# A change to a kernel

A Trainium2 kernel in Tile for eight cores. Each change is traced through the code before it is run; then its result is given, and at the end why.

## The inputs

From the reference program:

~~~python
D_MODEL = 1024
BATCH = 1
SEQ = 256
DEPTH = 2
N_A_LAYERS = DEPTH // 2
N_B_LAYERS = DEPTH - N_A_LAYERS
D_FF = 2816
A_HEADS = 8
A_KEY_DIM = 128
A_VAL_DIM = D_MODEL // A_HEADS
A_FORGET_DIM = A_HEADS * A_KEY_DIM
A_VAL_WIDTH = A_HEADS * A_VAL_DIM
A_IN_WIDTH = 2 * A_FORGET_DIM + 2 * A_VAL_WIDTH
A_CHUNK = 64
B_WINDOWS = (128, 512, 2048)
B_DILATIONS = (1, 4, 16)
B_GROUPS = 3
B_HEADS = 16
B_HEAD_DIM = D_MODEL // B_HEADS
B_QKV_WIDTH = B_GROUPS * B_HEADS * B_HEAD_DIM
B_BLOCK = 128
NUM_BUCKETS = 32
MAX_DISTANCE = 2048
EPS = 1e-6
kernel_name = 'yoco_hgrn2_dilated_macaron'
_drawn_inputs = setup_float32
def setup_float32(seed: int = 0) -> dict:
    key = jax.random.key(0)
    ks = jax.random.split(key, 16)
    def dense(k, shape, fan_in):
        return jax.random.normal(k, shape, jnp.float32) * fan_in ** -0.5
    def gain(k, shape):
        return 1.0 + 0.1 * jax.random.normal(k, shape, jnp.float32)
    return {
        'x': jax.random.normal(ks[0], (BATCH, SEQ, D_MODEL), jnp.float32),
        'norm_gain': gain(ks[1], (DEPTH, 3, D_MODEL)),
        'ffn_w_in': dense(ks[2], (DEPTH, 2, D_MODEL, 2 * D_FF), D_MODEL),
        'ffn_w_out': dense(ks[3], (DEPTH, 2, D_FF, D_MODEL), D_FF),
        'a_w_in': dense(ks[4], (N_A_LAYERS, D_MODEL, A_IN_WIDTH), D_MODEL),
        'a_lb_logits': 0.5 * jax.random.normal(ks[5], (N_A_LAYERS + 1, A_FORGET_DIM), jnp.float32),
        'a_out_gain': gain(ks[6], (N_A_LAYERS, A_VAL_DIM)),
        'a_w_out': dense(ks[7], (N_A_LAYERS, A_VAL_WIDTH, D_MODEL), A_VAL_WIDTH),
        'kv_norm': gain(ks[8], (D_MODEL,)),
        'w_kv': dense(ks[9], (D_MODEL, 2 * B_QKV_WIDTH), D_MODEL),
        'k_gain': gain(ks[10], (B_GROUPS, B_HEAD_DIM)),
        'b_w_q': dense(ks[11], (N_B_LAYERS, D_MODEL, B_QKV_WIDTH), D_MODEL),
        'b_q_gain': gain(ks[12], (N_B_LAYERS, B_GROUPS, B_HEAD_DIM)),
        'b_w_o': dense(ks[13], (N_B_LAYERS, B_HEADS * B_HEAD_DIM, D_MODEL), B_HEADS * B_HEAD_DIM),
        'rel_bias': 0.5 * jax.random.normal(ks[14], (NUM_BUCKETS, B_GROUPS * B_HEADS), jnp.float32),
    }
def setup_float32(seed=0):
    import zlib
    import numpy as np
    out = dict(_drawn_inputs(seed))
    spreads = {}
    factors = {'kv_norm': 2.856, 'k_gain': 3.849, 'b_q_gain': 4.094}
    for name, (base, spread) in spreads.items():
        noise = np.random.default_rng([zlib.crc32(name.encode()), seed]).standard_normal(out[name].shape)
        drawn = base * np.exp(spread * noise) if base else spread * noise
        out[name] = __import__('jax').numpy.asarray(drawn.astype(out[name].dtype))
    for name, factor in factors.items():
        out[name] = (out[name] * factor).astype(out[name].dtype)
    return out
def setup_inputs():
    return {k: jnp.asarray(v).astype(jnp.bfloat16) for k, v in setup_float32(0).items()}
~~~

## The kernel

This version passes the check below. Parts that the changes do not touch are left out, as marked.

~~~python
import math
import numpy as np
import ml_dtypes
import concourse.bass as bass
from concourse import mybir
BF = mybir.dt.bfloat16
HF = mybir.dt.float16
F32 = mybir.dt.float32
U16 = mybir.dt.uint16
AF = mybir.ActivationFunctionType
ALU = mybir.AluOpType
AX = mybir.AxisListType
EPS = 1e-6
NEG = -1.0e30
WIN = (128, 512, 2048)
DIL = (1, 4, 16)
SHARD = ("core_a", "core_b", "hbm")
MT = ((0, 128), (128, 128), (256, 96))
def input_shard_spec():
    return {
        "ffn_w_out": (None, None, SHARD, None),
        "a_w_out": (None, None, SHARD),
        "b_w_o": (None, None, SHARD),
    }
def _bucket(dist):
    dist = np.asarray(dist, np.int32)
    large = 16 + (np.log(np.maximum(dist, 1) / 16) / math.log(2048 / 16) * 16).astype(np.int32)
    large = np.minimum(large, 31)
    return np.where(dist < 16, dist, large).astype(np.int32)
def _consts():
    I = np.eye(128, dtype=np.float32)
    blk = np.arange(128) // 64
    s = np.arange(128)
    same = (s[:, None] // 32) == (s[None, :] // 32)
# ... lines 35 to 53 left out
class _Ev:
    def __init__(self, t=None, eng=None):
        self.t, self.eng = t, eng
    def set(self, o):
        self.t, self.eng = o.t, o.eng
class _Order:
    HOP = 0.18
    def __init__(self, slots):
        self.clk = {e: 0.0 for e in ("PE", "DVE", "ACT", "POOL", "SP")}
        self.free_at = {k: [0.0] * n for k, n in slots.items()}
        self.fibers = []
        self.table = "silu"
    def add(self, gen, prio=0.0):
        f = [gen, None, prio]
        self.fibers.append(f)
        self._step(f, None)
    def _step(self, f, val):
        try:
            f[1] = f[0].send(val) if f[1] is not None else next(f[0])
        except StopIteration:
            self.fibers.remove(f)
    def free(self, pool, ev):
        self.free_at[pool].append(ev.t + self.HOP)
    def run(self):
        while self.fibers:
            best = None
            for f in self.fibers:
                eng, dur, deps, pool, tab = (tuple(f[1]) + (None, None))[:5]
                if any(d.t is None for d in deps):
                    continue
                st = self.clk[eng]
                if pool:
                    if not self.free_at[pool]:
                        continue
                    st = max(st, min(self.free_at[pool]))
                for d in deps:
                    st = max(st, d.t + (0.0 if d.eng == eng else self.HOP))
                sw = tab is not None and tab != self.table
                key = st + f[2] + (1.0 if sw else 0.0)
                if best is None or key < best[0] - 1e-9:
                    best = (key, st + (1.3 if sw else 0.0), f, eng, dur, pool, tab)
            assert best is not None, "streams wait for each other"
            _, st, f, eng, dur, pool, tab = best
            if pool:
                self.free_at[pool].remove(min(self.free_at[pool]))
            if tab is not None:
                self.table = tab
            self.clk[eng] = st + dur
            self._step(f, _Ev(st + dur, eng))
def kernel(tc, ins, outs):
    nc = tc.nc
    out = outs[0]
    pe, dve, act, pool_e, sp = nc.tensor, nc.vector, nc.scalar, nc.gpsimd, nc.sync
    ET = mybir.EngineType
    c_main, c_small = _consts()
    t_main = nc.inline_tensor(c_main, name="c_main")
    t_small = nc.inline_tensor(c_small, name="c_small")
    bias_dram = nc.dram_tensor("bias_scratch", (6, 384), BF, kind="Internal")
    S = _Order({"mm": 4, "bg": 1, "red": 2})
    MM = 0.056
    XLAT = 1.45
    with tc.sbuf_pool(name="big", bufs=1) as P, \
            tc.sbuf_pool(name="wts", bufs=3) as PW, \
            tc.psum_pool(name="mm", bufs=4) as Pmm, tc.psum_pool(name="bg", bufs=1) as Pbg, \
            tc.psum_pool(name="red", bufs=2) as Pred, \
            tc.manual_schedule(engines={ET.PE, ET.Activation, ET.DVE, ET.Pool, ET.SP}):
        pid = sp.partition_id()
        o352 = sp.snap(pid * 352)
        o128 = sp.snap(pid * 128)
        o2 = sp.snap(pid * 2)
        early = PW.tile([128, 5632], BF, name="wi")
        xt = early[:, 0:2048].rearrange("p (h d) -> p h d", h=2)
        xs = P.tile([128, 2, 128], BF, name="xs")
        cst = P.tile([128, 7 * 128 + 512], BF, name="cst")
        rows = P.tile([6, 128], BF, name="rows")
        rowsb = P.tile([10, 128], BF, name="rowsb")
        rows0 = P.tile([8, 128], BF, name="rows0")
        csm = P.tile([32, 1152], BF, name="csm")
        oh = csm[:, 0:384]
        mrow = csm[0:6, 384:1152].bitcast(F32)
        rel = P.tile([32, 3, 2], BF, name="rel")
        x2 = ins["x"][0]
        ng = ins["norm_gain"]
        act.dma_start(out=cst[:, 0:128], in_=t_main[:, 0:128])
        sp.dma_start(out=xt[:, 0], in_=x2[0:128, :])
        act.dma_start(out=rows0[:, :], in_=ng[0, 0].rearrange("(k p) -> k p", p=128))
        act.dma_start(out=xt[:, 1], in_=x2[128:256, :])
        WI = {}
        WO = {}
        DEPTH = 3
        chain = []
        def wdma(metered, out, in_):
            i = sp.dma_start(out=out, in_=in_)
            if metered and len(chain) >= DEPTH:
                tc.add_manual_dep(i.ins, chain[-DEPTH].ins.name,
                                  mybir.DependencyInfo(mybir.DependencyClass.Sync, mybir.DependencyReason.DATA),
                                  reason="pace")
            chain.append(i)
        def load_wi(l, j, n, metered=True):
            w = PW.tile([128, 8, 2, 352], BF, name="wi")
            v = ins["ffn_w_in"][l, j].rearrange("(k p) (t f) -> p k t f", p=128, t=2)
            for k in range(0, 8, n):
                for t in range(2 if n > 1 else 1):
                    if n > 1:
                        wdma(metered, w[:, k:k + n, t], v[:, k:k + n, t, bass.ds(o352, 352)])
                    else:
                        wdma(metered, w[:, k], v[:, k, :, bass.ds(o352, 352)])
            WI[l, j] = w
        def load_wo(l, j, metered=True):
            w = PW.tile([128, 3, 1024], BF, name="wo")
            v = ins["ffn_w_out"][l, j]
            wdma(metered, w[:, 0, :], v[0:128])
            wdma(metered, w[:, 1, :], v[128:256])
            wdma(metered, w[0:96, 2, :], v[256:352])
            WO[l, j] = w
# ... lines 169 to 171 left out
        sp.dma_start(out=xs[:], in_=x2.rearrange("(h p) d -> p h d", p=128)[:, :, bass.ds(o128, 128)])
        sp.dma_start(out=rows[:, :], in_=ng.rearrange("a b d -> (a b) d")[:, bass.ds(o128, 128)])
        WA = P.tile([128, 8, 4, 128], BF, name="WA", tag="WA")
        va = ins["a_w_in"][0].rearrange("(k p) (t f) -> p k t f", p=128, t=4)
        for k in range(4):
            wdma(True, WA[:, k], va[:, k, :, bass.ds(o128, 128)])
        sp.dma_start(out=rowsb[0:2, :], in_=ins["a_lb_logits"][:, bass.ds(o128, 128)])
        sp.dma_start(out=rowsb[2:3, :], in_=ins["kv_norm"][bass.ds(o128, 128)].unsqueeze(0))
        for k in range(4, 6):
            wdma(True, WA[:, k], va[:, k, :, bass.ds(o128, 128)])
        sp.dma_start(out=rowsb[3:4, :], in_=ins["a_out_gain"][0].unsqueeze(0))
        sp.dma_start(out=rowsb[4:7, :].rearrange("p (a d) -> p a d", a=2),
                     in_=ins["k_gain"][:, :].unsqueeze(1).to_broadcast([3, 2, 64]))
        for k in range(6, 8):
            wdma(True, WA[:, k], va[:, k, :, bass.ds(o128, 128)])
        sp.dma_start(out=rowsb[7:10, :].rearrange("p (a d) -> p a d", a=2),
                     in_=ins["b_q_gain"][0].unsqueeze(1).to_broadcast([3, 2, 64]))
        WAO = P.tile([128, 8, 128], BF, name="WAO")
        vo = ins["a_w_out"][0].rearrange("(k p) c -> p k c", p=128)
        wdma(True, WAO[:, 0:4], vo[:, 0:4])
        wdma(True, WAO[:, 4:8], vo[:, 4:8])
        sp.dma_start(out=csm[:], in_=t_small[:])
        sp.dma_start(out=rel[:], in_=ins["rel_bias"].rearrange("b (g h) -> b g h", g=3)[:, :, bass.ds(o2, 2)])
        WKV = P.tile([128, 8, 6, 128], BF, name="WKV")
        WQ = P.tile([128, 8, 3, 128], BF, name="WQ", tag="WA")
        WBO = P.tile([128, 8, 128], BF, name="WBO")
        load_wi(0, 1, 2)
        load_wo(0, 1)
        def late_loads():
            sp.dma_start(out=bias_dram[:, :], in_=brow[:])
            load_wi(1, 0, 2)
            load_wo(1, 0)
            src = bass.AP(tensor=bias_dram, offset=0, ap=[[1, 128], [384, 6], [1, 256]])
            sp.dma_start(out=bt[:], in_=src)
            vk = ins["w_kv"].rearrange("(k p) (t f) -> p k t f", p=128, t=6)
            for k in range(8):
                for t in range(2):
                    wdma(True, WKV[:, k, 3 * t:3 * t + 3], vk[:, k, 3 * t:3 * t + 3, bass.ds(o128, 128)])
            vq = ins["b_w_q"][0].rearrange("(k p) (t f) -> p k t f", p=128, t=3)
            for k in range(8):
                wdma(True, WQ[:, k], vq[:, k, :, bass.ds(o128, 128)])
            vb = ins["b_w_o"][0].rearrange("(k p) c -> p k c", p=128)
            wdma(True, WBO[:, 0:4], vb[:, 0:4])
            wdma(True, WBO[:, 4:8], vb[:, 4:8])
            load_wi(1, 1, 2)
            load_wo(1, 1)
        ident = cst[:, 0:128]
        ident_half = cst[:, 128:256]
        flip = cst[:, 256:384]
        ones = cst[:, 384:512]
        tri = cst[:, 768:896].bitcast(U16)
        cmask = cst[:, 896:1408].rearrange("p (c e) -> p c e", c=4)
        ones_mean = P.tile([128, 1], F32, name="ones_mean")
        dve.memset(ones_mean[:], 1.0 / (1024.0 * 16.0))
        guard = P.tile([128, 32], F32, name="guard")
        dve.memset(guard[:], 1e-36)
        vt = P.tile([128, 2, 3, 2, 128], HF, name="vt")
        pool_e.memset(vt[:], 0.0)
        khat = P.tile([128, 3, 256], HF, name="khat")
        qz = [P.tile([128, 2, 3, 128], HF, name=f"qz{h}") for h in range(2)]
        ptm = [P.tile([128, 128], HF, name=f"ptm{h}") for h in range(2)]
        for h in range(2):
            pool_e.memset(qz[h][:], 0.0)
            pool_e.memset(ptm[h][:], 0.0)
        identf = P.tile([128, 128], F32, name="identf")
        dve.tensor_copy(identf[:], ident)
        mhalf = P.tile([128, 1], F32, name="mhalf")
        pool_e.memset(mhalf[:], -0.5)
        def rsq(src, dst):
            pool_e.tensor_tensor(dst, src, mhalf[:], ALU.pow)
        def addeps(src):
            pool_e.tensor_scalar(src, src, EPS, None, ALU.add)
        def newton(a, n, dst, name):
            I32 = mybir.dt.int32
            y = P.tile([128, n], F32, name=f"{name}y")
            u = P.tile([128, n], F32, name=f"{name}u")
            v = P.tile([128, n], F32, name=f"{name}v")
            dve.tensor_scalar(y[:].bitcast(I32), a.bitcast(I32), -0.5, 1597463007.0, ALU.mult, ALU.add)
            for i in range(2):
                o = dst if i == 1 else y[:]
                dve.tensor_mul(u[:], y[:], y[:])
                dve.scalar_tensor_tensor(v[:], u[:], -0.5, a, ALU.mult, ALU.mult)
                dve.scalar_tensor_tensor(o, v[:], 1.5, y[:], ALU.add, ALU.mult)
        NEWT = 1.4
        POW = 0.52
        cols = P.tile([128, 6], F32, name="cols")
        colsb = P.tile([128, 10], F32, name="colsb")
        cols0 = P.tile([128, 8], F32, name="cols0")
        def gcol(i):
            return cols[:, i:i + 1] if i < 6 else colsb[:, 8 - i:9 - i] if i < 7 else colsb[:, 3:4]
        lbp = P.tile([128, 4], F32, name="lbp")
        lbn = P.tile([128, 1], F32, name="lbn")
        qk_gain = P.tile([128, 3], F32, name="qk_gain")
        bt = P.tile([128, 6, 256], BF, name="bt")
        brow = P.tile([6, 384], BF, name="brow")
# ... lines 267 to 269 left out
        ev_colsb = _Ev()
        NS = 40
        recv_tiles = []
        def rt(shape, dt, name):
            t = P.tile(shape, dt, name=name)
            recv_tiles.append(t)
            return t
        RA = {}
        for h in range(2):
            for st in range(4):
                RA["a2a", st, h] = rt([128, 8, 128], HF, f"ra2a{st}{h}")
            for st in range(2):
                RA["o", st, h] = rt([128, 8, 128], HF, f"ro{st}{h}")
            for st in range(5):
                RA["x", st, h] = rt([128, 8, 128], HF, f"rx{st}{h}")
                RA["ss", st, h] = rt([128, 128], F32, f"rss{st}{h}")
            RA["kv", h] = rt([128, 8, 128], HF, f"rkv{h}")
            RA["fin", h] = rt([128, 8, 128], BF, f"rfin{h}")
        with tc.collective(replica_groups=[list(range(8))], shared_outs=[t[:] for t in recv_tiles],
                           sems=NS) as cc:
            sems = iter(cc.sems)
            def bcast(dst, src, **kw):
                s = next(sems)
                inc = cc.remote_dma_broadcast_einops(dst, src, remote_sem=s, **kw)
                cc.wait_inc(s, inc, acquire=[dst])
            def W(name, h, shape, dt, bufs=1):
                return P.tile(shape, dt, name=f"{name}{h}", bufs=bufs)
            class H:
                pass
            HS = [H(), H()]
            E_khat = [_Ev(), _Ev()]
            E_vt = [_Ev(), _Ev()]
            zstate = {}
            E_z = [_Ev(), _Ev()]
            def setup():
                e = yield ("PE", 0.1, [_Ev(11.5, "SP")], "red")
                ptr = Pred.tile([128, 6], BF, name="red")
                pe.transpose(ptr[:], rows[:], ident[0:6, 0:6])
                e = yield ("DVE", 0.1, [e])
                dve.tensor_copy(cols[:], ptr[:])
                S.free("red", e)
                ev_cols.set(e)
                e = yield ("PE", 0.1, [_Ev(21.0, "SP")], "red")
                ptr = Pred.tile([128, 10], BF, name="red")
                pe.transpose(ptr[:], rowsb[:], ident[0:10, 0:10])
                e = yield ("DVE", 0.3, [e])
                dve.tensor_copy(colsb[:], ptr[:])
                S.free("red", e)
                dve.tensor_sub(lbp[:, 0:1], colsb[:, 0:1], colsb[:, 1:2])
                dve.scalar_tensor_tensor(qk_gain[:], colsb[:, 4:7], 0.125, colsb[:, 7:10], ALU.mult, ALU.mult)
                e = yield ("ACT", 0.2, [e])
                act.activation(lbp[:, 1:2], lbp[:, 0:1], AF.Tanh, scale=0.5)
                e = yield ("DVE", 0.4, [e])
                dve.tensor_scalar(lbp[:, 2:3], lbp[:, 1:2], -0.25, 0.25, ALU.mult, ALU.add)
                dve.tensor_scalar(lbp[:, 3:4], lbp[:, 2:3], -1.0, 1.0, ALU.mult, ALU.add)
                dve.tensor_scalar(lbn[:], lbp[:, 2:3], -1.0, None, ALU.mult)
                ev_colsb.set(e)
                e = yield ("PE", 0.2, [_Ev(24.0, "SP")], "bg")
                pb = Pbg.tile([6, 384], F32, name="bg")
                pe.matmul(pb[:], rel[:].rearrange("b g h -> b (g h)"), oh, start=True, stop=True)
                e = yield ("DVE", 0.45, [e])
                dve.tensor_add(brow[:], pb[:], mrow)
                S.free("bg", e)
                e = yield ("SP", 0.5, [e])
                late_loads()
                ev_bt.set(_Ev(45.0, "DVE"))
            def start(h):
                o = HS[h]
                ex = _Ev((2.4, 3.2)[h], "SP")
                ecst = _Ev(3.0, "SP")
                if h == 0:
                    e = yield ("PE", 0.1, [ecst], "red")
                    ptr = Pred.tile([128, 8], BF, name="red")
                    pe.transpose(ptr[:], rows0[:], ident[0:8, 0:8])
                    e = yield ("DVE", 0.1, [e])
                    dve.tensor_copy(cols0[:], ptr[:])
                    S.free("red", e)
                    ev_c0.set(e)
                ec0 = ev_c0
                x0 = P.tile([128, 8, 128], HF, name=f"x0{h}")
                exs = []
                for b in range(2):
                    e = yield ("PE", 0.43, [ex, ecst], "mm")
                    pt = Pmm.tile([128, 4, 128], BF, name="mm")
                    for k in range(4):
                        pe.transpose(pt[:, k], xt[:, h, (4 * b + k) * 128:(4 * b + k + 1) * 128], ident)
                    if b:
                        ea = yield ("ACT", 0.64, [e, ec0])
                        for k in range(4):
                            act.activation(x0[:, 4 + k], pt[:, k], AF.Copy, scale=cols0[:, 4 + k:5 + k])
                    else:
                        ea = yield ("DVE", 0.6, [e, ec0])
                        dve.tensor_mul(x0[:, 0:4], pt[:], cols0[:, 0:4].unsqueeze(2).to_broadcast([128, 4, 128]))
                    S.free("mm", ea)
                    exs.append(ea)
                o.x, o.ex = x0, exs[1] if exs[1].t > exs[0].t else exs[0]
                o.er = _Ev()
                o.erg = _Ev()
                S.add(rstart(h, ex))
            def rstart(h, ex):
                e = yield ("ACT", 1.0, [ex])
                junk = early[:, 2048 + 1024 * h:3072 + 1024 * h]
                ss0 = P.tile([128, 1], F32, name=f"ss0{h}")
                act.activation(junk, xt[:, h], AF.Square, scale=1.0 / 32, accum_out=ss0[:])
                e = yield ("POOL", POW, [e])
                rcs = W("rcss", h, [128, 1], F32)
                addeps(ss0[:])
                rsq(ss0[:], rcs[:])
                e_rc = _Ev(e.t, e.eng)
                e_rc.rcs = rcs
                yield from rbcast(h, e_rc)
            def rbcast(h, e_rc):
                o = HS[h]
                e = yield ("PE", 0.43, [e_rc], "red")
                pr3 = Pred.tile([128, 128], F32, name="red")
                pe.matmul(pr3[:], e_rc.rcs[:].to_broadcast([128, 128]), identf[:], start=True, stop=True)
                e = yield ("ACT", 0.16, [e])
                rb = W("rb", h, [128, 128], F32)
                act.copy(rb[:], pr3[:])
                S.free("red", e)
                o.rb = rb
                o.er.set(e)
            def rchain(h, st, ess, e_rc):
                o = HS[h]
                e = yield ("PE", 0.1, [ess], "red")
                pr2 = Pred.tile([128, 1], F32, name="red")
                pe.matmul(pr2[:], RA["ss", st, h][:], ones_mean[:], start=True, stop=True)
                e = yield ("DVE", 0.07, [e])
                a = W(f"ra{st}", h, [128, 1], F32)
                dve.tensor_scalar(a[:], pr2[:], EPS, None, ALU.add)
                S.free("red", e)
                e = yield ("POOL", POW, [e])
                rcs = W(f"rcs{st}", h, [128, 1], F32)
                rsq(a[:], rcs[:])
                e_rc.a, e_rc.rcs = a, rcs
                e_rc.set(e)
                yield from rbcast(h, e_rc)
            def residual(h):
                o = HS[h]
                exs = _Ev(12.0, "SP")
                e = yield ("PE", 0.1, [exs], "red")
                pt = Pred.tile([128, 128], BF, name="red")
                pe.transpose(pt[:], xs[:, h], ident)
                e = yield ("DVE", 0.2, [e])
                r0 = P.tile([128, 128], F32, name=f"res{h}", bufs=2)
                dve.tensor_copy(r0[:], pt[:])
                S.free("red", e)
                o.resid = r0
                yield from regain(h, 1, e, o.erg)
            def regain(h, gi, e, ev):
                o = HS[h]
                e = yield ("DVE", 0.14, [e, ev_cols])
                rg = W("rg", h, [128, 128], F32)
                dve.tensor_scalar(rg[:], o.resid[:], gcol(gi), None, ALU.mult)
                o.rg = rg
                ev.set(e)
            def post(pr, e, h, st, gi, gnext, kv=False):
                o = HS[h]
                e1 = yield ("DVE", 0.46, [e, o.erg])
                pay = W("pay", h, [128, 128], HF)
                dve.scalar_tensor_tensor(pay[:], pr, gcol(gi), o.rg[:], ALU.mult, ALU.add)
                xnew = P.tile([128, 128], F32, name=f"res{h}", bufs=2)
                dve.tensor_add(xnew[:], pr, o.resid[:])
                S.free("red", e1)
                o.resid = xnew
                eb = yield ("POOL", 0.06, [_Ev(e1.t - 0.2, "DVE")])
                dst = RA["x", st, h]
                bcast(dst[:], pay[:], repeat="R p f -> S p R f")
                o.x, o.ex = dst, _Ev(eb.t + XLAT, "DMA")
                o.er = _Ev()
                e = yield ("DVE", 0.2, [e1])
                sq = W("sq", h, [128, 128], HF)
                dve.tensor_mul(sq[:], xnew[:], xnew[:])
                e2 = yield ("PE", 0.06, [e], "red")
                pss = Pred.tile([128, 128], F32, name="red")
                pe.matmul(pss[:], ones, sq[:], start=True, stop=True)
                e = yield ("ACT", 0.16, [e2])
                srow = W("srow", h, [16, 128], F32)
                act.copy(srow[:], pss[0:16, :])
                S.free("red", e)
                eb = yield ("POOL", 0.06, [e])
                bcast(RA["ss", st, h][:], srow[:], repeat="R p f -> S (R p) f")
                o.e_rc = _Ev()
                S.add(rchain(h, st, _Ev(eb.t + XLAT - 0.3, "DMA"), o.e_rc))
                if kv:
                    e = yield ("DVE", 0.2, [e1])
                    pay2 = W("pay2", h, [128, 128], HF)
                    dve.tensor_scalar(pay2[:], xnew[:], gcol(6), None, ALU.mult)
                    eb = yield ("POOL", 0.06, [e])
                    bcast(RA["kv", h][:], pay2[:], repeat="R p f -> S p R f")
                    S.add(kvproj(h, _Ev(eb.t + XLAT, "DMA"), o.e_rc), 0.4)
                if gnext is not None:
                    o.erg = _Ev()
                    S.add(regain(h, gnext, e1, o.erg), 0.3)
            def ffn(l, j, h, st, gi, gnext, kv=False, last=False):
                o = HS[h]
                wi, wo = WI[l, j], WO[l, j]
                x, ex, er = o.x, o.ex, o.er
                first = (l, j) == (0, 0)
                hb = W("hb", h, [128, 3, 128], HF)
                ehb = [_Ev(), _Ev(), _Ev()]
                def glu(m, pg, e):
                    M = MT[m][1]
                    e1 = yield ("DVE", 0.2, [e, er])
                    gr = W("gr", h, [128, 128], F32, 2)
                    dve.tensor_mul(gr[0:M], pg[0:M, 0], o.rb[0:M])
                    e2 = yield ("ACT", 0.2, [e1], None, "silu")
                    sg = W("sg", h, [128, 128], HF, 2)
                    act.activation(sg[0:M], gr[0:M], AF.Silu)
                    e3 = yield ("DVE", 0.2, [e1])
                    ur = W("ur", h, [128, 128], HF, 2)
                    dve.tensor_mul(ur[0:M], pg[0:M, 1], o.rb[0:M])
                    S.free("mm", e3)
                    e4 = yield ("DVE", 0.14, [e2, e3])
                    dve.tensor_mul(hb[0:M, m], ur[0:M], sg[0:M])
                    ehb[m].set(e4)
                if first and h == 0:
                    pgs = []
                    for m, (c0, M) in enumerate(MT):
                        yield ("PE", 0.0, [ex], "mm")
                        pgs.append(Pmm.tile([128, 2, 128], F32, name="mm"))
                    for k in range(8):
                        e = yield ("PE", 6 * MM, [ex, _Ev(4.2 + 0.55 * k, "DMA")])
                        for m, (c0, M) in enumerate(MT):
                            for t in range(2):
                                pe.matmul(pgs[m][0:M, t], wi[:, k, t, c0:c0 + M], x[:, k],
                                          start=(k == 0 and t == 0), stop=k == 7, skip_group_check=True)
                    for m in range(3):
                        S.add(glu(m, pgs[m], e))
                else:
                    for m, (c0, M) in enumerate(MT):
                        e = yield ("PE", 16 * MM, [ex, _Ev(8.6 if first else 0.0, "DMA")], "mm")
                        pg = Pmm.tile([128, 2, 128], F32, name="mm")
                        for t in range(2):
                            for k in range(8):
                                pe.matmul(pg[0:M, t], wi[:, k, t, c0:c0 + M], x[:, k], start=k == 0, stop=k == 7)
                        S.add(glu(m, pg, e))
                ebg = yield ("PE", 0.0, [ehb[0]], "bg")
                po = Pbg.tile([128, 8, 128], F32, name="bg")
                for m, (c0, M) in enumerate(MT):
                    if last:
                        e = yield ("PE", 8 * MM, [ehb[m]])
                        for b in range(2):
                            pe.matmul(po[:, 4 * b:4 * b + 4], hb[0:M, m], wo[0:M, m, b * 512:(b + 1) * 512],
                                      start=m == 0, stop=m == 2)
                    else:
                        e = yield ("PE", 8 * MM, [ehb[m]])
                        for s in range(8):
                            pe.matmul(po[:, s], wo[0:M, m, s * 128:(s + 1) * 128], hb[0:M, m],
                                      start=(m == 0 and s % 4 == 0), stop=m == 2, skip_group_check=True)
                part = W("part", h, [128, 8, 128], HF)
                ea = yield ("ACT", 0.48, [e])
                act.copy(part[:, 0:4], po[:, 0:4])
                eb = yield ("DVE", 0.6, [e])
                dve.tensor_copy(part[:, 4:8], po[:, 4:8])
                S.free("bg", eb if eb.t > ea.t else ea)
                dst = RA["a2a", sta[l, j], h]
                et = yield ("POOL", 0.06, [ea, eb])
                bcast(dst[:], part[:], rearrange="R P S F -> S P R F")
                if last:
                    e = yield ("PE", 0.2, [], "red")
                    prt = Pred.tile([128, 128], F32, name="red")
                    pe.transpose(prt[:], o.resid[:], identf[:])
                    e = yield ("ACT", 0.2, [e])
                    rT = W("rT", h, [128, 128], F32)
                    act.copy(rT[:], prt[:])
                    S.free("red", e)
                er_ = yield ("PE", 8 * MM, [_Ev(et.t + XLAT, "DMA")], "red")
                pr = Pred.tile([128, 128], F32, name="red")
                for r in range(8):
                    pe.matmul(pr[:], ident_half, dst[:, r], start=r == 0, stop=r == 7)
                if not last:
                    yield from post(pr[:], er_, h, st, gi, gnext, kv=kv)
                    return
                e = yield ("DVE", 0.2, [er_])
                fs = W("fs", h, [128, 128], BF)
                dve.tensor_add(fs[:], pr[:], rT[:])
                S.free("red", e)
                e = yield ("POOL", 0.06, [e])
                fd = RA["fin", h]
                bcast(fd[:], fs[:], repeat="R p f -> S p R f")
                e = yield ("SP", 0.5, [_Ev(e.t + XLAT, "DMA")])
                sp.dma_start(out=out[0, h * 128:(h + 1) * 128, :].rearrange("p (r f) -> p r f", r=8), in_=fd[:])
            sta = {(0, 0): 0, (0, 1): 1, (1, 0): 2, (1, 1): 3}
            def hgrn(h):
                o = HS[h]
                x, ex, er, e_rc = o.x, o.ex, o.er, o.e_rc
                ef = yield ("PE", 16 * MM, [ex], "mm")
                pm = Pmm.tile([128, 2, 128], F32, name="mm")
                for i, t in enumerate((1, 0)):
                    for k in range(8):
                        pe.matmul(pm[:, i], WA[:, k, t], x[:, k], start=k == 0, stop=k == 7)
                ev = yield ("PE", 8 * 0.11, [ex], "mm")
                pv = Pmm.tile([128, 2, 128], F32, name="mm")
                for k in range(8):
                    pe.matmul(pv[:], x[:, k], WA[:, k, 2:4], start=k == 0, stop=k == 7)
                vb = W("vb", h, [128, 128], HF)
                sg = W("hsg", h, [128, 128], HF)
                e_v, e_vx = _Ev(), _Ev()
                vx = W("vx", h, [128, 4, 128], HF)
                def vside():
                    e = yield ("ACT", 0.25, [ev, e_rc])
                    act.activation(vb[:], pv[:, 0], AF.Copy, scale=e_rc.rcs[:])
                    e_v.set(e)
                    e2 = yield ("ACT", 0.25, [ev, e_rc], None, "silu")
                    act.activation(sg[:], pv[:, 1], AF.Silu, scale=e_rc.rcs[:])
                    S.free("mm", e2)
                    e3 = yield ("DVE", 0.34, [e])
                    dve.tensor_mul(vx[:], vb[:].unsqueeze(1).to_broadcast([128, 4, 128]), cmask)
                    e_vx.set(e3)
                S.add(vside(), 0.1)
                e = yield ("DVE", 0.2, [ef, er])
                fr = W("fr", h, [128, 128], F32)
                dve.tensor_mul(fr[:], pm[:, 0], o.rb[:])
                eT = yield ("ACT", 0.2, [e])
                T = W("T", h, [128, 128], F32)
                act.activation(T[:], fr[:], AF.Tanh, scale=0.5)
                e = yield ("DVE", 0.2, [e])
                qr = W("qr", h, [128, 128], F32)
                dve.tensor_mul(qr[:], pm[:, 1], o.rb[:])
                S.free("mm", e)
                eq = yield ("ACT", 0.2, [e], None, "silu")
                sq = W("hq", h, [128, 128], F32)
                act.activation(sq[:], qr[:], AF.Silu)
                e = yield ("DVE", 0.4 + 0.6, [eT, ev_colsb])
                f = W("f", h, [128, 128], F32)
                dve.tensor_scalar(f[:], T[:], lbp[:, 2:3], lbp[:, 3:4], ALU.mult, ALU.add)
                cp = W("cp", h, [128, 128], F32)
                for c in range(4):
                    cs = slice(32 * c, 32 * c + 32)
                    dve.tensor_tensor_scan(cp[:, cs], f[:, cs], guard[:], 1.0, ALU.mult, ALU.max)
                e = yield ("DVE", 0.87 + 0.25 + 0.45, [e])
                rc = W("hrc", h, [128, 128], F32)
                dve.reciprocal(rc[:], cp[:])
                kk = W("kk", h, [128, 128], F32)
                dve.tensor_scalar(kk[:], T[:], lbn[:], lbp[:, 2:3], ALU.mult, ALU.add)
                kh = W("kh", h, [128, 128], BF)
                dve.tensor_mul(kh[:], kk[:], rc[:])
                ek = e
                eqh = yield ("DVE", 0.2, [eq])
                qh = W("qh", h, [128, 128], BF)
                dve.tensor_mul(qh[:], sq[:], cp[:])
                e = yield ("PE", 0.06, [ek], "red")
                pk = Pred.tile([128, 128], BF, name="red")
                pe.transpose(pk[:], kh[:], ident)
                ekT = yield ("ACT", 0.16, [e])
                khT = W("khT", h, [128, 128], BF)
                act.copy(khT[:], pk[:])
                S.free("red", ekT)
                es = yield ("PE", 0.06, [eqh, ek], "red")
                psc = Pred.tile([128, 128], F32, name="red")
                pe.matmul(psc[:], kh[:], qh[:], start=True, stop=True)
                ep = yield ("DVE", 0.2, [es])
                dve.copy_predicated(ptm[h][:], tri, psc[:])
                S.free("red", ep)
                eu = yield ("PE", 0.22, [ekT, e_vx], "mm")
                pu = Pmm.tile([128, 4, 128], F32, name="mm")
                pe.matmul(pu[:], khT[:], vx[:], start=True, stop=True)
                epo = yield ("PE", 0.06, [ep, e_v], "mm")
                po = Pmm.tile([128, 128], F32, name="mm")
                pe.matmul(po[:], ptm[h][:], vb[:], start=True, stop=False, skip_group_check=True)
                ez = eu
                if h == 1:
                    yield ("ACT", 0.0, [E_z[0]])
                for c in range(4):
                    first = h == 0 and c == 0
                    if not first:
                        pz, pl, pez = zstate["z"]
                        sb = W("sb", 0, [128, 128], HF, 4)
                        eb = yield ("ACT", 0.29, [pez])
                        act.activation(sb[:], pz, AF.Copy, scale=pl)
                        epo = yield ("PE", 0.06, [eb, epo])
                        pe.matmul(po[32 * c:32 * c + 32, :], qh[:, 32 * c:32 * c + 32], sb[:],
                                  start=False, stop=c == 3, skip_group_check=True)
                    if not (h == 1 and c == 3):
                        z = W("z", 0, [128, 128], F32, 5)
                        if first:
                            e = yield ("DVE", 0.2, [eu])
                            dve.tensor_copy(z[:], pu[:, c])
                        else:
                            e = yield ("DVE", 0.26, [eu, pez])
                            dve.scalar_tensor_tensor(z[:], pz, pl, pu[:, c], ALU.mult, ALU.add)
                        zstate["z"] = (z[:], cp[:, 32 * c + 31:32 * c + 32], e)
                        last_z = e
                S.free("mm", last_z)
                if h == 0:
                    E_z[0].set(last_z)
                e = yield ("ACT", 0.25, [epo])
                junk = W("hj", h, [128, 128], F32)
                oss = W("oss", h, [128, 1], F32)
                act.activation(junk[:], po[:], AF.Square, scale=128.0 ** -0.5, accum_out=oss[:])
                e = yield ("POOL", POW, [e])
                orc = W("orc", h, [128, 1], F32)
                addeps(oss[:])
                rsq(oss[:], orc[:])
                e = yield ("DVE", 0.26, [e])
                pt = W("opt", h, [128, 128], HF)
                dve.scalar_tensor_tensor(pt[:], po[:], orc[:], sg[:], ALU.mult, ALU.mult)
                S.free("mm", e)
                e = yield ("PE", 0.06, [e], "red")
                pp = Pred.tile([128, 128], F32, name="red")
                pe.matmul(pp[:], pt[:], ident, start=True, stop=True)
                e = yield ("ACT", 0.25, [e])
                pay = W("opay", h, [128, 128], HF)
                act.activation(pay[:], pp[:], AF.Copy, scale=gcol(7))
                S.free("red", e)
                dst = RA["o", 0, h]
                e = yield ("POOL", 0.06, [e])
                bcast(dst[:], pay[:], repeat="R p f -> S p R f")
                yield from outproj(WAO, dst, e, h, 1, 2, 3)
            def outproj(w, src, e, h, st, gi, gnext):
                e = yield ("PE", 8 * MM, [_Ev(e.t + XLAT, "DMA")], "red")
                pr = Pred.tile([128, 128], F32, name="red")
                for r in range(8):
                    pe.matmul(pr[:], w[:, r], src[:, r], start=r == 0, stop=r == 7)
                yield from post(pr[:], e, h, st, gi, gnext)
            def headnorm(pm, e, a, tag):
# ... lines 687 to 703 left out
                pT = Pmm.tile([128, 3, 128], F32, name="mm")
# ... lines 705 to 708 left out
            def kvproj(h, ex, fut):
# ... lines 710 to 712 left out
                pk = Pmm.tile([128, 384], F32, name="mm")
# ... lines 714 to 716 left out
                pv = Pmm.tile([128, 3, 2, 64], F32, name="mm")
# ... lines 718 to 730 left out
            def attn(h):
# ... lines 732 to 737 left out
                pq = Pmm.tile([128, 384], F32, name="mm")
                for k in range(8):
                    pe.matmul(pq[:], x[:, k], WQ[:, k], start=k == 0, stop=k == 7)
                ewait = yield ("DVE", 0.0, [e_rc])
                pT, e = yield from headnorm(pq, e, e_rc.a, h)
                e1 = yield ("ACT", 0.3, [e])
# ... lines 744 to 759 left out
            def head(h, hh, eq, box, done):
# ... lines 761 to 774 left out
                for gi, gs in enumerate(groups):
                    e = yield ("PE", 2 * len(gs) * MM * nt, deps, pool)
                    if pool == "mm":
                        ps = Pmm.tile([128, 512], F32, name="mm")
                    else:
                        ps = Pbg.tile([128, 1024], F32, name="bg")
# ... lines 781 to 805 left out
                for j in range(nt):
                    ep = yield ("PE", 3 * MM, [e], "mm")
                    pT = Pmm.tile([128, 3, 128], F32, name="mm")
# ... lines 809 to 818 left out
                    if not box:
                        yield ("PE", 0.0, [], "red")
                        if not box:
                            box.append(Pred.tile([128, 128], F32, name="red"))
# ... lines 823 to 834 left out
            def stream(h):
                if h == 1:
                    yield ("PE", 0.0, [_Ev(3.0, "SP")])
                yield from start(h)
                S.add(residual(h), 0.3)
                yield from ffn(0, 0, h, 0, 1, 2)
                yield from hgrn(h)
                yield from ffn(0, 1, h, 2, 3, 4, kv=True)
                yield from ffn(1, 0, h, 3, 4, 5)
                yield from attn(h)
                yield from ffn(1, 1, h, 5, 5, None, last=True)
# ... lines 846 to 850 left out
~~~

## The check

Each version is built for the chip and then run in the instruction-level simulator with its race detector on. The run must end, and the outputs must be finite and agree with the reference within bounds. A version can fail by a data race, a semaphore race, a deadlock, NaN or inf, wrong values, a read of memory that it has not written, or a refusal by the build. The simulator fills memory that was never written with NaN and refuses most reads of bytes that still belong to an earlier tile. Tile gives a tile its slot at its first write; tiles of one tag take their slots in the order in which the code first writes them, while other ready work may be reordered; a deadlock over slots is found when the kernel is built. The race detector takes semaphore waits and drains, with what follows from them, as order. Queue order serves between TensorE's matmuls and transposes, except in the row-tile case below; on another engine it does not order a compute instruction's write after an earlier compute instruction's read, whatever the distance. It also counts as data races, when nothing orders them, two engines on one PSUM bank and 32-partition quadrant, reads included; two matmuls from different row tiles of one tiling mode into one bank and quadrant; and two Pool instructions in which different Q7 cores both read or both write the same 16 partitions, the cores being counted from each operand's start partition. A wait on an engine's compute instruction covers its earlier compute instructions. Most reads of SBUF or PSUM bytes last written under another tensor's name are refused, padding included.

## Change 1, to the kernel above

~~~diff
--- before.py
+++ after.py
@@ -98,8 +98,10 @@
                 self.free_at[pool].remove(min(self.free_at[pool]))
             if tab is not None:
                 self.table = tab
+            ev = _Ev(st + dur, eng)
+            ev.gap = st - self.clk[eng]
             self.clk[eng] = st + dur
-            self._step(f, _Ev(st + dur, eng))
+            self._step(f, ev)
 def kernel(tc, ins, outs):
     nc = tc.nc
     out = outs[0]
@@ -110,8 +112,8 @@
     t_small = nc.inline_tensor(c_small, name="c_small")
     bias_dram = nc.dram_tensor("bias_scratch", (6, 384), BF, kind="Internal")
     S = _Order({"mm": 4, "bg": 1, "red": 2})
-    MM = 0.056
-    XLAT = 1.45
+    MM = 0.066
+    XLAT = 1.6
     with tc.sbuf_pool(name="big", bufs=1) as P, \
             tc.sbuf_pool(name="wts", bufs=3) as PW, \
             tc.psum_pool(name="mm", bufs=4) as Pmm, tc.psum_pool(name="bg", bufs=1) as Pbg, \
@@ -197,16 +199,18 @@
         WBO = P.tile([128, 8, 128], BF, name="WBO")
         load_wi(0, 1, 2)
         load_wo(0, 1)
+        load_wi(1, 0, 2)
+        def bias_store():
+            load_wo(1, 0)
+            sp.dma_start(out=bias_dram[:, :], in_=brow[:])
         def late_loads():
-            sp.dma_start(out=bias_dram[:, :], in_=brow[:])
-            load_wi(1, 0, 2)
-            load_wo(1, 0)
             src = bass.AP(tensor=bias_dram, offset=0, ap=[[1, 128], [384, 6], [1, 256]])
-            sp.dma_start(out=bt[:], in_=src)
             vk = ins["w_kv"].rearrange("(k p) (t f) -> p k t f", p=128, t=6)
             for k in range(8):
                 for t in range(2):
                     wdma(True, WKV[:, k, 3 * t:3 * t + 3], vk[:, k, 3 * t:3 * t + 3, bass.ds(o128, 128)])
+                if k == 1:
+                    sp.dma_start(out=bt[:], in_=src)
             vq = ins["b_w_q"][0].rearrange("(k p) (t f) -> p k t f", p=128, t=3)
             for k in range(8):
                 wdma(True, WQ[:, k], vq[:, k, :, bass.ds(o128, 128)])
@@ -301,6 +305,9 @@
             E_vt = [_Ev(), _Ev()]
             zstate = {}
             E_z = [_Ev(), _Ev()]
+            def warm(ps, e):
+                for _ in range(min(12, int((e.gap - 0.4) / 0.26))):
+                    pe.matmul(ps[:].rearrange("p a b -> p (a b)"), ident, cst[:, 256:512], start=True, stop=True)
             def setup():
                 e = yield ("PE", 0.1, [_Ev(11.5, "SP")], "red")
                 ptr = Pred.tile([128, 6], BF, name="red")
@@ -309,7 +316,7 @@
                 dve.tensor_copy(cols[:], ptr[:])
                 S.free("red", e)
                 ev_cols.set(e)
-                e = yield ("PE", 0.1, [_Ev(21.0, "SP")], "red")
+                e = yield ("PE", 0.1, [_Ev(17.0, "SP")], "red")
                 ptr = Pred.tile([128, 10], BF, name="red")
                 pe.transpose(ptr[:], rowsb[:], ident[0:10, 0:10])
                 e = yield ("DVE", 0.3, [e])
@@ -324,13 +331,14 @@
                 dve.tensor_scalar(lbp[:, 3:4], lbp[:, 2:3], -1.0, 1.0, ALU.mult, ALU.add)
                 dve.tensor_scalar(lbn[:], lbp[:, 2:3], -1.0, None, ALU.mult)
                 ev_colsb.set(e)
-                e = yield ("PE", 0.2, [_Ev(24.0, "SP")], "bg")
+                e = yield ("PE", 0.2, [_Ev(19.0, "SP")], "bg")
                 pb = Pbg.tile([6, 384], F32, name="bg")
                 pe.matmul(pb[:], rel[:].rearrange("b g h -> b (g h)"), oh, start=True, stop=True)
                 e = yield ("DVE", 0.45, [e])
                 dve.tensor_add(brow[:], pb[:], mrow)
                 S.free("bg", e)
                 e = yield ("SP", 0.5, [e])
+                bias_store()
                 late_loads()
                 ev_bt.set(_Ev(45.0, "DVE"))
             def start(h):
@@ -450,7 +458,7 @@
                 eb = yield ("POOL", 0.06, [e])
                 bcast(RA["ss", st, h][:], srow[:], repeat="R p f -> S (R p) f")
                 o.e_rc = _Ev()
-                S.add(rchain(h, st, _Ev(eb.t + XLAT - 0.3, "DMA"), o.e_rc))
+                S.add(rchain(h, st, _Ev(eb.t + XLAT - 0.3, "DMA"), o.e_rc), -0.4)
                 if kv:
                     e = yield ("DVE", 0.2, [e1])
                     pay2 = W("pay2", h, [128, 128], HF)
@@ -498,9 +506,12 @@
                         S.add(glu(m, pgs[m], e))
                 else:
                     for m, (c0, M) in enumerate(MT):
-                        e = yield ("PE", 16 * MM, [ex, _Ev(8.6 if first else 0.0, "DMA")], "mm")
+                        e = yield ("PE", 8 * MM, [ex, _Ev(8.6 if first else 0.0, "DMA")], "mm")
                         pg = Pmm.tile([128, 2, 128], F32, name="mm")
+                        warm(pg, e)
                         for t in range(2):
+                            if t:
+                                e = yield ("PE", 8 * MM, [ex])
                             for k in range(8):
                                 pe.matmul(pg[0:M, t], wi[:, k, t, c0:c0 + M], x[:, k], start=k == 0, stop=k == 7)
                         S.add(glu(m, pg, e))
@@ -554,19 +565,23 @@
             def hgrn(h):
                 o = HS[h]
                 x, ex, er, e_rc = o.x, o.ex, o.er, o.e_rc
-                ef = yield ("PE", 16 * MM, [ex], "mm")
+                ef = yield ("PE", 8 * MM, [ex], "mm")
                 pm = Pmm.tile([128, 2, 128], F32, name="mm")
+                warm(pm, ef)
                 for i, t in enumerate((1, 0)):
+                    if i:
+                        ef = yield ("PE", 8 * MM, [ex])
                     for k in range(8):
                         pe.matmul(pm[:, i], WA[:, k, t], x[:, k], start=k == 0, stop=k == 7)
-                ev = yield ("PE", 8 * 0.11, [ex], "mm")
+                ev = yield ("PE", 4 * 0.13, [ex], "mm")
                 pv = Pmm.tile([128, 2, 128], F32, name="mm")
                 for k in range(8):
+                    if k == 4:
+                        ev = yield ("PE", 4 * 0.13, [ex])
                     pe.matmul(pv[:], x[:, k], WA[:, k, 2:4], start=k == 0, stop=k == 7)
                 vb = W("vb", h, [128, 128], HF)
                 sg = W("hsg", h, [128, 128], HF)
-                e_v, e_vx = _Ev(), _Ev()
-                vx = W("vx", h, [128, 4, 128], HF)
+                e_v = _Ev()
                 def vside():
                     e = yield ("ACT", 0.25, [ev, e_rc])
                     act.activation(vb[:], pv[:, 0], AF.Copy, scale=e_rc.rcs[:])
@@ -574,9 +589,6 @@
                     e2 = yield ("ACT", 0.25, [ev, e_rc], None, "silu")
                     act.activation(sg[:], pv[:, 1], AF.Silu, scale=e_rc.rcs[:])
                     S.free("mm", e2)
-                    e3 = yield ("DVE", 0.34, [e])
-                    dve.tensor_mul(vx[:], vb[:].unsqueeze(1).to_broadcast([128, 4, 128]), cmask)
-                    e_vx.set(e3)
                 S.add(vside(), 0.1)
                 e = yield ("DVE", 0.2, [ef, er])
                 fr = W("fr", h, [128, 128], F32)
@@ -598,11 +610,12 @@
                 for c in range(4):
                     cs = slice(32 * c, 32 * c + 32)
                     dve.tensor_tensor_scan(cp[:, cs], f[:, cs], guard[:], 1.0, ALU.mult, ALU.max)
-                e = yield ("DVE", 0.87 + 0.25 + 0.45, [e])
+                ekk = yield ("ACT", 0.25, [eT, ev_colsb])
+                kk = W("kk", h, [128, 128], F32)
+                act.activation(kk[:], T[:], AF.Identity, bias=lbp[:, 2:3], scale=lbn[:])
+                e = yield ("DVE", 0.87 + 0.45, [e, ekk])
                 rc = W("hrc", h, [128, 128], F32)
                 dve.reciprocal(rc[:], cp[:])
-                kk = W("kk", h, [128, 128], F32)
-                dve.tensor_scalar(kk[:], T[:], lbn[:], lbp[:, 2:3], ALU.mult, ALU.add)
                 kh = W("kh", h, [128, 128], BF)
                 dve.tensor_mul(kh[:], kk[:], rc[:])
                 ek = e
@@ -622,9 +635,11 @@
                 ep = yield ("DVE", 0.2, [es])
                 dve.copy_predicated(ptm[h][:], tri, psc[:])
                 S.free("red", ep)
-                eu = yield ("PE", 0.22, [ekT, e_vx], "mm")
+                eu = yield ("PE", 0.22, [ekT, e_v], "mm")
                 pu = Pmm.tile([128, 4, 128], F32, name="mm")
-                pe.matmul(pu[:], khT[:], vx[:], start=True, stop=True)
+                for c in range(4):
+                    cs = slice(32 * c, 32 * c + 32)
+                    pe.matmul(pu[:, c], khT[cs, :], vb[cs, :], start=True, stop=True)
                 epo = yield ("PE", 0.06, [ep, e_v], "mm")
                 po = Pmm.tile([128, 128], F32, name="mm")
                 pe.matmul(po[:], ptm[h][:], vb[:], start=True, stop=False, skip_group_check=True)
@@ -644,14 +659,14 @@
                     if not (h == 1 and c == 3):
                         z = W("z", 0, [128, 128], F32, 5)
                         if first:
-                            e = yield ("DVE", 0.2, [eu])
-                            dve.tensor_copy(z[:], pu[:, c])
+                            e = yield ("ACT", 0.16, [eu])
+                            act.copy(z[:], pu[:, c])
                         else:
                             e = yield ("DVE", 0.26, [eu, pez])
                             dve.scalar_tensor_tensor(z[:], pz, pl, pu[:, c], ALU.mult, ALU.add)
                         zstate["z"] = (z[:], cp[:, 32 * c + 31:32 * c + 32], e)
                         last_z = e
-                S.free("mm", last_z)
+                S.free("mm", last_z if last_z.t > epo.t else epo)
                 if h == 0:
                     E_z[0].set(last_z)
                 e = yield ("ACT", 0.25, [epo])
~~~

### Trace

1. The hunks in order.
- `_Order.run`: the event passed to a fiber gains `ev.gap`.
- `MM` and `XLAT` change: planner numbers only, so they alter issue order.
- `load_wi(1, 0, 2)` moves ahead of all fibers. `bias_store` loads `wo` (1,0), then stores `brow`. The `bt` load moves behind the k=1 `WKV` loads. Tags `wi` and `wo`, 3 slots each.
- `warm`: up to 12 matmuls into a `[128, 2, 128]` F32 tile of tag `mm`.
- `setup`: the times 21.0 and 24.0 become 17.0 and 19.0; `bias_store()` is called before `late_loads()`.
- `post`: `rchain` gets priority -0.4.
- `ffn`: the 16-matmul step is split in two, and `warm(pg, e)` is added.
- `hgrn` projections: both steps are split, and `warm(pm, ef)` is added.
- `hgrn`: `vx` and `e_vx` are removed; `kk` moves from VectorE to ScalarE.
- `hgrn`: `pu` is produced by four matmuls over 32-partition slices of `khT` and `vb`.
- `hgrn`: the first `z` copy moves to ScalarE, and the planner's free time for `pu` changes.

2. `ev.gap`. `warm` reads `e.gap` where `e` comes straight from a `yield`. `run` sets `ev.gap = st - self.clk[eng]` before `self.clk[eng]` is advanced and passes that object through `_step`. In `ffn` and `hgrn` `yield from` carries it unchanged. Events built elsewhere by `_Ev(...)` are never handed to `warm`. A gap of 0.2 gives int(-0.77) = 0 trips; 2.0 gives 6; 10 gives 12 by the `min`. No missing attribute.

3. `warm` operands. `ident` is [128,128] BF, and `cst[:, 256:512]` is 256 columns, `flip` and `ones`. The output `"p a b -> p (a b)"` is [128,256] F32, 1 KiB, half a bank. The contraction is 128 rows, as in the following matmuls, so the row tile is the same. The real group then begins with `start=k == 0`, which clears the bits and overwrites. For m=2, M=96 and only rows 0:96 are read, by `pg[0:M, 0]` and `pg[0:M, 1]`. The load that fills `cst[:, 256:512]` is in left-out lines, but `ones` is also read by `post`. The warm values are never read, so this closes on the `start` flag.

4. Split groups. Does a second fiber's matmul between halves damage a sum? In `ffn`, t=0 runs k=0..7 to `stop`, then the fiber yields, then t=1 begins with start and clears the bank's bits. The t=0 data are complete and stay. `pm` works alike with i=0, 1. `pv` starts once at k=0, pauses before k=4 and resumes with start False; a fiber that runs meanwhile holds another tile, hence another bank. The second yields ask for no pool, so a fiber holding a slot does not need another one to finish its group. `glu` and `vside` get the second half's event. Closed.

5. The moved `load_wi(1, 0, 2)`. Tag `wi` has 3 slots: `early`, and `wi` for (0,0) (its load lies in left-out lines; `ffn` reads `WI[0, 0]`), then (0,1), then (1,0), fourth, so it needs the slot of `early`. The reads of `early` (`xt` transposes in `start`, the Square in `rstart`, its `junk` output) are now traced after this load is written. Is there a cycle? The (1,0) load must wait for the release of `early`, which depends on all its accessors. Those need `xt`, `ident` and `rows0`, all issued on SP or ACT ahead of the blocked load. On SP, behind the blocked load come only `bias_store`, `late_loads` and the output. The transposes of `start` stand at about 3 µs in the plan, ahead of anything needing those. `rowsb`, `csm` and `rel` are also issued before the load. No cycle appears.

6. `bias_store` and `bt`. `wo` (0,0), (0,1), (1,0) take three slots, so `wo` (1,0) waits on no release. `brow` is written by `dve.tensor_add(brow[:], pb[:], mrow)` before the `SP` yield, and the store precedes `late_loads` with the `bt` read, which still follows in trace order on the same DRAM tensor. `WKV` has its own slot. The earlier planner times do not remove data dependencies. Closed.

7. `kk` on ScalarE. `act.activation(kk[:], T[:], AF.Identity, bias=lbp[:, 2:3], scale=lbn[:])` gives lbn·T + lbp2, the same affine as the removed line. Both [128,1] pointers are legal for ACTIVATE, and `ev_colsb` is set after `lbn` is written. The multiply into `kh` follows with `ekk` as a dependency. Closed.

8. `vx` removal. The old product masked `vb` into four 128-column blocks and one 128-row matmul filled `pu`. If the mask selects partitions 32c to 32c+31 for block c, then slicing by `cs` gives the same sum; `_consts` is partly left out, but the later update by `cp[:, 32 * c + 31:...]` matches that block length. The wait on `e_vx` becomes `e_v`, set after `vb` is written. Values agree.

9. The new `pu` matmuls: `pe.matmul(pu[:, c], khT[cs, :], vb[cs, :], start=True, stop=True)`.
- c=0: operands from partitions 0-31, row tile 0; output `pu[:, 0]`, bytes 0-511 of the bank, partitions 0-127.
- c=1: partitions 32-63, row tile 32; bytes 512-1023.
- c=3: partitions 96-127, row tile 96; bytes 1536-2047.
Start partitions 0, 32, 64, 96 are legal. `pu` is 4·128·4 = 2048 bytes, exactly one bank. All four outputs therefore lie in one bank and cover all four quadrants.

10. Are the four ordered? They are issued back to back on TensorE with no yield and no other engine's instruction between; they share no bytes of output, and their inputs are only read. Both being TensorE matmuls, Tile puts no semaphore between them and leaves queue order. The Trainium skill, under PSUM, says that different row tiles cannot access the same bank at once and that software must keep them apart; under TensorE it says matmuls in different row groups run concurrently, starting about 4 ns apart. Disjoint columns do not help, since the conflict goes by bank and quadrant. The check states that queue order does not serve across row tiles. The pair c=0, c=1 already meets the condition, in `hgrn(0)`, and again in `hgrn(1)`. This is a PSUM bank conflict on any schedule.

11. Would `start=True` on each c also spoil values? It clears bits only; each group is a single matmul, so finished columns keep their data. No separate value fault.

12. `act.copy(z[:], pu[:, c])` at c=0 for h=0. ScalarE may read PSUM. The next reader of `pu`, VectorE's `scalar_tensor_tensor`, takes `pz`, which that copy wrote, so a wait separates the two engines on the bank. Later trips chain through `z` on VectorE. `S.free` changes only the plan. Closed.

13. Weighing. The row-tile conflict in `pu` is certain and independent of ordering choices. The slot order around `early` would be met earlier, at build, if it failed, but step 5 finds no cycle. Legality checks found nothing refused. The forecast is that the build succeeds and the race detector reports two TensorE writes from different row tiles in the bank of `pu`.

Verdict before the run: it fails with a data race (chance of passing: 5 in 100).

### Result

The version failed with a data race.

~~~text
concourse.bass_interp.WorkerRaceCondition: Worker process crashed during simulation: 1 (exit code 1), 2 (exit code 1), 3 (exit code 1), 4 (exit code 1), 5 (exit code 1), 6 (exit code 1), 7 (exit code 1), 8 (exit code 1)
Worker 1 raised bass_rust.PsumBankConflict: PSUM bank conflict (core 0): PE WRITE(mm_772) and the earlier PE WRITE(mm_772) both use PSUM bank 3, partitions 0-31, and nothing orders them: the earlier instruction is PE instruction #482 and engine PE is only synchronized with PE instructions through #476. PSUM collision: two Tensor Engine matmuls from different row tiles (stationary operands at SBUF partitions 0 and 32, tiling mode 32x128) write the same PSUM bank quadrant (partitions 0-127 and 0-127) without ordering. The PE array runs different row tiles of one tiling mode concurrently; on trn2 [cut]
Prior Instruction I-773 :  PE Matmult out=[dt.float32@mm_772_set:[[512, 128], [1, 128]]] in=[dt.float16@vb0_697_set:[[128, 32], [1, 128]], dt.bfloat16@khT0_763_set:[[128, 32], [1, 128]]] start_tensor_calc=True stop_tensor_calc=True tile_size=(32, 128) tile_position=(0, 0) ldweights=False  layer=timed_kernel
Current Instruction I-774 :  PE Matmult out=[dt.float32@mm_772_set+128:[[512, 128], [1, 128]]] in=[dt.float16@vb0_697_set+4096:[[128, 32], [1, 128]], dt.bfloat16@khT0_763_set+4096:[[128, 32], [1, 128]]] start_tensor_calc=True stop_tensor_calc=True tile_size=(32, 128) tile_position=(32, 0) ldweights=False  layer=timed_kernel
Prior Instruction Traceback:
File "kernel.py", line 864, in kernel
S.run()
File "kernel.py", line 104, in run
self._step(f, ev)
File "kernel.py", line 72, in _step
f[1] = f[0].send(val) if f[1] is not None else next(f[0])
File "kernel.py", line 856, in stream
yield fr
~~~

## Why change 1 failed

Another version passed the same check. Against the failing version:

~~~diff
--- before.py
+++ after.py
@@ -581,7 +581,8 @@
                     pe.matmul(pv[:], x[:, k], WA[:, k, 2:4], start=k == 0, stop=k == 7)
                 vb = W("vb", h, [128, 128], HF)
                 sg = W("hsg", h, [128, 128], HF)
-                e_v = _Ev()
+                e_v, e_vx = _Ev(), _Ev()
+                vx = W("vx", h, [128, 4, 128], HF)
                 def vside():
                     e = yield ("ACT", 0.25, [ev, e_rc])
                     act.activation(vb[:], pv[:, 0], AF.Copy, scale=e_rc.rcs[:])
@@ -589,6 +590,9 @@
                     e2 = yield ("ACT", 0.25, [ev, e_rc], None, "silu")
                     act.activation(sg[:], pv[:, 1], AF.Silu, scale=e_rc.rcs[:])
                     S.free("mm", e2)
+                    e3 = yield ("POOL", 0.9, [e])
+                    pool_e.tensor_mul(vx[:], vb[:].unsqueeze(1).to_broadcast([128, 4, 128]), cmask)
+                    e_vx.set(e3)
                 S.add(vside(), 0.1)
                 e = yield ("DVE", 0.2, [ef, er])
                 fr = W("fr", h, [128, 128], F32)
@@ -635,11 +639,9 @@
                 ep = yield ("DVE", 0.2, [es])
                 dve.copy_predicated(ptm[h][:], tri, psc[:])
                 S.free("red", ep)
-                eu = yield ("PE", 0.22, [ekT, e_v], "mm")
+                eu = yield ("PE", 0.22, [ekT, e_vx], "mm")
                 pu = Pmm.tile([128, 4, 128], F32, name="mm")
-                for c in range(4):
-                    cs = slice(32 * c, 32 * c + 32)
-                    pe.matmul(pu[:, c], khT[cs, :], vb[cs, :], start=True, stop=True)
+                pe.matmul(pu[:], khT[:], vx[:], start=True, stop=True)
                 epo = yield ("PE", 0.06, [ep, e_v], "mm")
                 po = Pmm.tile([128, 128], F32, name="mm")
                 pe.matmul(po[:], ptm[h][:], vb[:], start=True, stop=False, skip_group_check=True)
~~~

The message names two TensorE writes of `mm_772` in PSUM bank 3, with stationary operands at SBUF partitions 0 and 32, tile positions (0, 0) and (32, 0). They come from `pe.matmul(pu[:, c], khT[cs, :], vb[cs, :], start=True, stop=True)` with c=0 and c=1: `cs` is 0:32, then 32:64, so the contraction of 32 rows selects a different row tile each time. `pu` is [128, 4, 128] F32, 2048 bytes a partition, one whole bank, and both outputs cover partitions 0-127. Nothing waits between them: the message has PE synchronized only through its instruction #476, while the earlier write is #482.

The deciding rule stands in the message and in the Trainium skill on PSUM: different row tiles may not access one bank at the same time, and software must keep them apart. Disjoint columns do not help.

The repair's third hunk returns to one matmul of 128 rows, `pe.matmul(pu[:], khT[:], vx[:], start=True, stop=True)`; the first two restore the masked `vx` it needs, built on Pool. That cures the fault. The fault is real on a chip: the skill reports measured collisions, error 1004 at four or more fp32 columns per matmul, and these have 128.

The trace in hindsight. Steps 9 and 10 decided it, with the right pair and the right rule. The list in step 5 of what follows the blocked load on SP agrees with the printed lines: after `load_wi(1, 0, 2)`, which stands ahead of `S.run()`, the only SP DMAs printed are those of `bias_store`, of `late_loads` and of the output store. The pass of the other version, which keeps the early `load_wi(1, 0, 2)`, `warm` and the split groups, settles steps 3 to 5 for the simulator. Steps 3, 5 and 8 leaned on left-out lines: the load of `cst[:, 256:512]`, the (0,0) loads and the mask in `_consts`.

To carry over. When one full-height matmul is split into matmuls over partition slices of its operands, check that the slices' outputs go to different PSUM banks or quadrants, or that a wait or an explicit drain separates them; queue order and disjoint columns are not enough across row tiles of one tiling mode.
